# A change to a kernel

A Trainium2 kernel in Tile. Each change is traced through the code before it is run; then its result is given, and at the end why.

## The inputs

From the reference program:

~~~python
D_MODEL = 1024
BATCH = 1
SEQ = 512
DEPTH = 2
CHUNK = 64
Q_BLOCK = 128
N_MIXERS = 2
N_RET_LAYERS = (DEPTH + 1) // 2
N_DIFF_LAYERS = DEPTH // 2
MIX_WIDTH = D_MODEL
MEM_LEN = 256
MEM_HEADS = 4
MEM_HEAD_DIM = 64
MEM_WIDTH = MEM_HEADS * MEM_HEAD_DIM
MAIN_WIDTH = MIX_WIDTH - MEM_WIDTH
RET_HEADS = 6
RET_V_DIM = MAIN_WIDTH // RET_HEADS
RET_QK_DIM = RET_V_DIM // 2
DIFF_HEADS = 6
DIFF_HEAD_DIM = MAIN_WIDTH // (2 * DIFF_HEADS)
DIFF_V_DIM = 2 * DIFF_HEAD_DIM
IN_WIDTH = 3 * MAIN_WIDTH + MEM_WIDTH
FFN_DIM = -(-8 * D_MODEL // (3 * 256)) * 256
EPS = 1e-6
kernel_name = 'hybrid_retention_diffattn_block'
_drawn_inputs = setup_inputs
def setup_inputs(seed: int = 0) -> dict:
    key = jax.random.key(seed)
    ks = jax.random.split(key, 24)
    n = jax.random.normal
    f = jnp.float32
    def gain(k, shape):
        return 1.0 + 0.02 * n(k, shape, f)
    return {
        'x': n(ks[0], (BATCH, SEQ, D_MODEL), f),
        'mem': n(ks[1], (BATCH, MEM_LEN, D_MODEL), f),
        'attn_norm_w': gain(ks[2], (DEPTH, D_MODEL)),
        'w_in': n(ks[3], (DEPTH, D_MODEL, IN_WIDTH), f) * D_MODEL ** -0.5,
        'w_out': n(ks[4], (DEPTH, MIX_WIDTH, D_MODEL), f) * MIX_WIDTH ** -0.5,
        'mem_norm_w': gain(ks[5], (D_MODEL,)),
        'w_mem_kv': n(ks[6], (DEPTH, D_MODEL, 2 * MEM_WIDTH), f) * D_MODEL ** -0.5,
        'mem_q_norm_w': gain(ks[7], (DEPTH, MEM_HEAD_DIM)),
        'mem_k_norm_w': gain(ks[8], (DEPTH, MEM_HEAD_DIM)),
        'ret_gn_w': gain(ks[9], (N_RET_LAYERS, RET_HEADS, RET_V_DIM)),
        'diff_q_norm_w': gain(ks[10], (N_DIFF_LAYERS, DIFF_HEAD_DIM)),
        'diff_k_norm_w': gain(ks[11], (N_DIFF_LAYERS, DIFF_HEAD_DIM)),
        'diff_lambda_q1': 0.1 * n(ks[12], (N_DIFF_LAYERS, DIFF_HEAD_DIM), f),
        'diff_lambda_k1': 0.1 * n(ks[13], (N_DIFF_LAYERS, DIFF_HEAD_DIM), f),
        'diff_lambda_q2': 0.1 * n(ks[14], (N_DIFF_LAYERS, DIFF_HEAD_DIM), f),
        'diff_lambda_k2': 0.1 * n(ks[15], (N_DIFF_LAYERS, DIFF_HEAD_DIM), f),
        'diff_subln_w': gain(ks[16], (N_DIFF_LAYERS, DIFF_V_DIM)),
        'ffn_norm_w': gain(ks[17], (DEPTH, D_MODEL)),
        'w_gate_up': n(ks[18], (DEPTH, D_MODEL, 2 * FFN_DIM), f) * D_MODEL ** -0.5,
        'w_down': n(ks[19], (DEPTH, FFN_DIM, D_MODEL), f) * FFN_DIM ** -0.5,
    }
def setup_inputs(seed=0):
    import zlib
    import numpy as np
    out = dict(_drawn_inputs(seed))
    spreads = {}
    factors = {'mem_norm_w': 8.0,
     'mem_q_norm_w': 8.0,
     'mem_k_norm_w': 8.0,
     'ret_gn_w': 4.634,
     'diff_q_norm_w': 5.833,
     'diff_k_norm_w': 6.27,
     'diff_lambda_q2': 200.0,
     'diff_subln_w': 109.597,
     'ffn_norm_w': 2.803,
     'diff_lambda_q1': 2.959}
    for name, (base, spread) in spreads.items():
        noise = np.random.default_rng([zlib.crc32(name.encode()), seed]).standard_normal(out[name].shape)
        drawn = base * np.exp(spread * noise) if base else spread * noise
        out[name] = __import__('jax').numpy.asarray(drawn.astype(out[name].dtype))
    for name, factor in factors.items():
        out[name] = (out[name] * factor).astype(out[name].dtype)
    return out
~~~

## The kernel

This version passes the check below. Parts that the changes do not touch are left out, as marked.

~~~python
import heapq
import math
from contextlib import ExitStack
import numpy as np
import concourse.bass as bass
import concourse.tile as tile
from concourse import mybir
from concourse._compat import with_exitstack
from concourse.masks import make_identity
F32 = mybir.dt.float32
F32R = mybir.dt.float32r
AF = mybir.ActivationFunctionType
ALU = mybir.AluOpType
AX = mybir.AxisListType
P = 128
D = 1024
T = 512
M = 256
KT = D // P
TT = T // P
DEPTH = 2
H = 6
HM = 4
DH = 64
MAIN = 768
FFN = 2816
NF = FFN // P
EPS = 1e-6
LAM_INIT = 0.8 - 0.6 * math.exp(-0.3)
SUBS = ((0, 8), (8, 16), (16, 22))
CW = 1024
C_ATT, C_FFN, C_MEM = 0, 16, 32
C_MQ, C_MK, C_GN, C_DQ, C_DK, C_SUB, C_LAM = 40, 42, 44, 50, 51, 52, 53
NPAR = C_LAM + 4 * DH
def in_blocks(layer):
    r = lambda a, n: list(range(a, a + n))
    if layer == 0:
        out = [("v1", r(1280, 256) + r(2304, 256)), ("v0", r(768, 512))]
        for p in range(3):
            out += [(f"q{p}", r(p * P, P)), (f"k{p}", r(384 + p * P, P))]
        out += [(f"g{h}", r(1536 + h * P, P)) for h in range(H)]
    else:
        q0, q1, q2 = [(f"qk{p}", r(p * 256, 256) + r(768 + p * 256, 256)) for p in range(3)]
        v0, v1, qc = ("v0", r(1536, 512)), ("v1", r(2048, 256)), ("qc", r(2304, 256))
        out = [q0, v0, qc, q1, q2, v1]
    return out
KV_AT = (2, 0)
def chunk_specs():
    specs = []
    r = lambda a, n: list(range(a, a + n))
    for l in range(DEPTH):
        for j, (name, cols) in enumerate(in_blocks(l)):
            if j == KV_AT[l]:
                for i in range(4):
                    specs.append((("kv", l, i), "w_mem_kv", l, i * 256, 2, r(0, 512)))
            n = len(cols) // P
            for i in range(n):
                specs.append((("in", l, name, i), "w_in", l, i * (D // n), KT // n, cols))
        for d in range(KT):
            specs.append((("out", l, d), "w_out", l, 0, KT, r(d * P, P)))
        for s, (f0, f1) in enumerate(SUBS):
            for f in range(f0, f1):
                for u in range(2):
                    specs.append((("gu", l, f, u), "w_gate_up", l, 0, KT, r(u * FFN + f * P, P)))
            for d in range(KT):
                specs.append((("down", l, s, d), "w_down", l, f0 * P, f1 - f0, r(d * P, P)))
    return specs
SPECS = chunk_specs()
INDEX = {s[0]: i for i, s in enumerate(SPECS)}
DELAY = {("pe", "act"): 0.20, ("pe", "dve"): 0.20, ("act", "pe"): 0.23, ("act", "dve"): 0.14,
         ("act", "pool"): 0.17, ("dve", "pe"): 0.20, ("dve", "act"): 0.13, ("dve", "pool"): 0.16,
         ("pool", "pe"): 0.20, ("pool", "dve"): 0.06, ("pool", "act"): 0.08}
EARLY = 0.3
def region(ap):
    step = ap.ap[0][0]
    lo = ap.offset % step
    return ap.tensor.name, lo, lo + 1 + sum(s * (n - 1) for s, n in ap.ap[1:])
def free_size(ap):
    n = 1
    for d in ap.shape[1:]:
        n *= d
    return n
class Weave:
    def __init__(self):
        self.n, self.q = 0, []
        self.clock = {"pe": 0.0, "dve": 0.0, "act": 0.0, "pool": 0.0, "dma": 0.0}
        self.written = {}
        self.floor = self.last = self.cur = 0.0
    @property
    def t(self):
        return self.clock["pe"]
    def add(self, gen, delay=0.0):
        heapq.heappush(self.q, (self.t + delay, self.n, gen))
        self.n += 1
    def run(self, engine, us, outs, ins):
        start = max(self.clock[engine], self.floor)
        for ap in ins + outs:
            name, lo, hi = region(ap)
            for a, b, end, by in self.written.get(name, ()):
                if a < hi and lo < b and by != engine:
                    start = max(start, end + DELAY.get((by, engine), 0.0))
        end = self.clock[engine] = start + us
        for ap in outs:
            name, lo, hi = region(ap)
            w = [z for z in self.written.get(name, ()) if z[0] < lo or z[1] > hi]
            self.written[name] = w + [(lo, hi, end, engine)]
        self.last = end
        self.cur = max(self.cur, end + 0.2)
    def backlog(self):
        return max(self.clock["dve"], self.clock["act"]) - self.t
    def step(self):
        due, _, gen = heapq.heappop(self.q)
        self.clock["pe"] = max(self.t, due - EARLY)
        self.cur = 0.0
        try:
            delay = next(gen)
        except StopIteration:
            return
        due = max(self.t, self.cur) if delay is None else self.t + delay
        heapq.heappush(self.q, (due, self.n, gen))
        self.n += 1
    def pump(self):
        while self.q and self.q[0][0] <= self.t + EARLY:
            self.step()
    def until(self, cond):
        for _ in range(100000):
            if cond():
                return
            self.step()
        raise RuntimeError("the side streams wait for each other")
class Engine:
    def __init__(self, weave, name, engine):
        self.weave, self.name, self.engine = weave, name, engine
    def __getattr__(self, op):
        call = getattr(self.engine, op)
        def go(out, *args, **kw):
            named = [v for k, v in kw.items() if isinstance(v, bass.AP) and k != "accum_out"]
            ins = [v for v in args if isinstance(v, bass.AP)] + named
            outs = [out] + [v for k, v in kw.items() if k == "accum_out"]
            n = free_size(ins[0] if op == "tensor_reduce" else out)
            if self.name == "pe":
                us = max(0.107, n * 0.000417) * (1 if ins[0].dtype == F32R or op == "transpose" else 4)
            elif self.name == "act":
                us = 0.09 + 0.00084 * n + 0.19 * ("accum_out" in kw)
            elif self.name == "pool":
                us = 0.3 + 0.165 * n if kw.get("op") == ALU.pow else 0.17 + 0.0021 * n
            elif self.name == "dma":
                us = n * P * 4 / 360e3
            else:
                us = 0.07 + 0.00104 * n + 0.06 * any(free_size(v) == 1 and n > 1 for v in ins[1:])
            self.weave.run(self.name, us, outs, ins)
            return call(out, *args, **kw)
        return go
@with_exitstack
def body(ctx: ExitStack, tc: tile.TileContext, x_d, mem_d, w_d, par_d, dec_d, ali_d, out_d):
    nc = tc.nc
    const = ctx.enter_context(tc.tile_pool(name="const", bufs=1))
    sb = ctx.enter_context(tc.tile_pool(name="sb", bufs=1))
    ps = ctx.enter_context(tc.tile_pool(name="ps", bufs=1, space=bass.MemoryType.PSUM))
    W = Weave()
    V, A, G = Engine(W, "dve", nc.vector), Engine(W, "act", nc.scalar), Engine(W, "pool", nc.gpsimd)
    TE, DMA = Engine(W, "pe", nc.tensor), Engine(W, "dma", nc.sync)
    uid = [0]
    def nm(s):
        uid[0] += 1
        return f"{s}_{uid[0]}"
    def page(tag, shape, bufs, dt=F32):
        return sb.tile(shape, dt, tag=tag, name=nm(tag), bufs=bufs)
    CAP = {"wk": 12, "qk": 16, "zo": 6, "tab": 3, "ps": 8, "acc": 4, "o": 2}
    free = dict(CAP)
    banks = [0.0] * CAP["ps"]
    def need(tag, n, also=None):
        W.until(lambda: free[tag] >= n and (also is None or free[also] >= n))
        for z in (tag, also) if also else (tag,):
            free[z] -= n
    def take(**tags):
        while any(free[tag] < n for tag, n in tags.items()):
            yield 0.5
        for tag, n in tags.items():
            free[tag] -= n
    def give(tag, n):
        free[tag] += n
        if tag == "ps":
            for _ in range(n):
                heapq.heappush(banks, W.last)
    def wk(shape, dt=F32):
        return page("wk", shape, CAP["wk"] + 1, dt)
    def qk(shape, dt=F32R):
        return page("qk", shape, CAP["qk"], dt)
    def zo(shape, dt=F32):
        return page("zo", shape, CAP["zo"], dt)
    def tab(shape):
        return page("tab", shape, 3)
    def small(n):
        return page("sm", [P, n], 24)
    def bank():
        b = ps.tile([P, 512], F32, tag="ps", name=nm("ps"), bufs=CAP["ps"])
        W.written[region(b[:, :])[0]] = [(0, 512, heapq.heappop(banks), "dve")]
        return b
    def acc():
        need("ps", 1, "acc")
        return bank()
    def f(ap):
        return ap.bitcast(F32)
    ident = const.tile([P, P], F32, name="ident")
    make_identity(nc, ident)
    ones = const.tile([P, P], F32, name="ones")
    nc.vector.memset(ones, 1.0)
    mhalf = const.tile([P, 16], F32, name="mhalf")
    nc.vector.memset(mhalf, -0.5)
    mvH = const.tile([P, 2, HM, P], F32R, name="mvH")
    mvL = const.tile([P, 2, HM, P], F32R, name="mvL")
    nc.gpsimd.memset(f(mvH), 0.0)
    nc.gpsimd.memset(f(mvL), 0.0)
    mkH = const.tile([P, 2, M], F32R, name="mkH")
    mkL = const.tile([P, 2, M], F32R, name="mkL")
    xT = [const.tile([P, T], F32, name=f"xT{k}") for k in range(KT)]
    par = const.tile([P, NPAR], F32, name="par")
    der = const.tile([P, 8], F32, name="der")
    def col(c):
        return par[:, c:c + 1]
    def mm3(out, a, b, start, stop):
        (aH, aL), (bH, bL) = a, b
        TE.matmul(out, lhsT=aH, rhs=bH, start=start, stop=False)
        TE.matmul(out, lhsT=aH, rhs=bL, start=False, stop=False)
        TE.matmul(out, lhsT=aL, rhs=bH, start=False, stop=stop)
    def transpose(out, src):
        TE.transpose(out, src, ident)
    def split_h(dH, src, scale=None):
        if scale is None:
            A.activation(dH, src, AF.Copy)
        else:
            A.activation(dH, src, AF.Copy, scale=scale)
    def split_l(dH, dL, src, scale=None):
        if scale is None:
            V.tensor_tensor(dL, src, f(dH), op=ALU.subtract)
        else:
            V.scalar_tensor_tensor(dL, src, scale, f(dH), op0=ALU.mult, op1=ALU.subtract)
    def split(dH, dL, src, scale=None):
        split_h(dH, src, scale)
        split_l(dH, dL, src, scale)
    def split_later(*parts):
        for dH, _, *src in parts:
            split_h(dH, *src)
        yield
        for p in parts:
            split_l(*p)
    def power(dst, src, n):
        G.tensor_tensor(dst, src, mhalf[:, :n], op=ALU.pow)
    loaded, staged = {}, {}
    def stage_load(i):
        if i in loaded or i >= len(SPECS):
            return
        n = SPECS[i][4] * len(SPECS[i][5])
        raw = page("wr", [P, CW], 3)
        parts = 2 if i < 4 else 1
        cuts = [slice(j * n // parts, (j + 1) * n // parts) for j in range(parts)]
        for s in cuts:
            DMA.dma_start(raw[:, s], w_d[i][:, s])
        loaded[i] = raw, cuts, n
    def stage(i):
        if i in staged or i >= len(SPECS):
            return
        stage_load(i)
        raw, cuts, n = loaded[i]
        W.floor = W.t
        wH = page("wh", [P, CW], 3, F32R)
        wL = page("wl", [P, CW], 3, F32R)
        for s in cuts:
            split_h(wH[:, s], raw[:, s])
            if SPECS[i][0][0] == "in" and SPECS[i][0][1] == 1:
                G.tensor_tensor(wL[:, s], raw[:, s], f(wH[:, s]), op=ALU.subtract)
            else:
                split_l(wH[:, s], wL[:, s], raw[:, s])
        W.floor = 0.0
        staged[i] = [t[:, :n].rearrange("p (k n) -> p k n", k=SPECS[i][4]) for t in (wH, wL)]
    def chunk(*key):
        i = INDEX[key]
        for j in range(3 if i > 3 else 1):
            stage(i + j)
        return staged.pop(i)
    def xw_page():
        return page("xw", [P, T], 2 * KT, F32R)
    def add_square(sq_sum, s, first):
        if first:
            A.activation(sq_sum, s, AF.Square)
        else:
            sq = tab([P, T])[:, :sq_sum.shape[1]]
            A.activation(sq, s, AF.Square)
            G.tensor_tensor(sq_sum, sq_sum, sq, op=ALU.add)
    def sum_squares(srcs, ntok):
        sq_sum = tab([P, T])[:, :ntok]
        for k, s in enumerate(srcs):
            add_square(sq_sum, s, k == 0)
        return sq_sum
    class Norm:
        pass
    def token_norm(srcs, ntok, out, bc=False, sq_sum=None):
        n = ntok // P
        if sq_sum is None:
            sq_sum = sum_squares(srcs, ntok)
        yield
        yield from take(ps=1)
        pr = bank()
        for t in range(n):
            TE.matmul(pr[:, t:t + 1], lhsT=sq_sum[:, t * P:(t + 1) * P], rhs=ones[:, 0:1], start=True, stop=True)
        m, e, r = [page("r", [P, TT], 8)[:, :n] for _ in range(3)]
        V.tensor_scalar(m, pr[:, :n], 1.0 / D, EPS, op0=ALU.mult, op1=ALU.add)
        V.tensor_scalar(e, m, EPS, None, op0=ALU.mult)
        power(r, m, n)
        give("ps", 1)
        out.m, out.em, out.r = m, e, r
        if bc:
            yield from take(wk=1)
            diag = wk([P, T])
            for t in range(TT):
                V.tensor_scalar(diag[:, t * P:(t + 1) * P], ident, r[:, t:t + 1], None, op0=ALU.mult)
            yield
            give("wk", 1)
            yield from take(ps=1)
            pb = bank()
            TE.matmul(pb, lhsT=ones, rhs=diag, start=True, stop=True)
            out.bc = tab([P, T])
            A.activation(out.bc, pb, AF.Copy)
            give("ps", 1)
    def norm_x(c, bc=False):
        xw = []
        for k in range(KT):
            h_, l_ = xw_page(), xw_page()
            split(h_, l_, xT[k], scale=col(c + k))
            xw.append((h_, l_))
        nrm = Norm()
        W.add(token_norm(xT, T, nrm, bc))
        W.pump()
        return xw, nrm
    def first_norm(c, nrm):
        xw, sq_sum = [], tab([P, T])
        def before(i):
            for k in (2 * i, 2 * i + 1):
                h_, l_ = xw_page(), xw_page()
                split(h_, l_, xT[k], scale=col(c + k))
                xw.append((h_, l_))
            for k in (2 * i, 2 * i + 1):
                add_square(sq_sum, xT[k], k == 0)
            if i == 3:
                W.add(token_norm(None, T, nrm, sq_sum=sq_sum))
        return xw, before
    def tok_block(layer, name, xw, evac, before=lambda i: None):
        accs = []
        for i in range(4):
            before(i)
            wH, wL = chunk("in", layer, name, i)
            for t in range(TT):
                ts = slice(t * P, (t + 1) * P)
                if i == 0:
                    accs.append(acc())
                for kk in range(2):
                    k = 2 * i + kk
                    mm3(accs[t], (xw[k][0][:, ts], xw[k][1][:, ts]), (wH[:, kk, :], wL[:, kk, :]), k == 0, k == KT - 1)
                if i == 3:
                    evac(t, accs[t])
                W.pump()
    def tok_block_half(layer, name, xw, evac):
        ws = [chunk("in", layer, name, i) for i in range(2)]
        for t in range(TT):
            a = acc()
            ts = slice(t * P, (t + 1) * P)
            for k in range(KT):
                w = ws[k // 4]
                mm3(a[:, :256], (xw[k][0][:, ts], xw[k][1][:, ts]), (w[0][:, k % 4, :], w[1][:, k % 4, :]), k == 0, k == KT - 1)
                if k == KT - 1:
                    evac(t, a[:, :256])
                if k % 4 == 3:
                    W.pump()
    def feat_tile(a, w, acts, first=True, last=True):
        for i, (k, act) in enumerate(acts):
            mm3(a, (w[0][:, k, :], w[1][:, k, :]), act, first and i == 0, last and i == len(acts) - 1)
            W.pump()
    def group_norm(src, em, groups, dst):
        n = groups * DH
        sq = wk([P, n])
        A.activation(sq, src, AF.Square)
        ms = small(groups)
        V.tensor_reduce(ms, sq.rearrange("p (g d) -> p g d", d=DH), axis=AX.X, op=ALU.add)
        mt, q = small(groups), small(groups)
        V.tensor_scalar(mt, ms, 1.0 / DH, em, op0=ALU.mult, op1=ALU.add)
        power(q, mt, groups)
        yield
        V.tensor_tensor(dst.rearrange("p (g d) -> p g d", d=DH), src.rearrange("p (g d) -> p g d", d=DH),
                                q.unsqueeze(2).to_broadcast([P, groups, DH]), op=ALU.mult)
    def head_norm(z, po, em):
        sq = wk([P, TT, P])
        A.activation(sq, po.rearrange("p (t e) -> p t e", t=TT), AF.Square)
        ms, mt, q = small(TT), small(TT), small(TT)
        V.tensor_reduce(ms, sq, axis=AX.X, op=ALU.add)
        V.scalar_tensor_tensor(mt, ms, 1.0 / P, em, op0=ALU.mult, op1=ALU.add)
        power(q, mt, TT)
        yield
        V.tensor_tensor(z, po.rearrange("p (t e) -> p t e", t=TT), q.unsqueeze(2).to_broadcast([P, TT, P]), op=ALU.mult)
    def mem_load(layer):
        if layer == 0:
            free["qk"] -= 8
            hs, ls = [[qk([P, 2, M]) for _ in range(4)] for _ in range(2)]
        else:
            hs, ls = [[page("v", [P, 3, M], 8, F32R) for _ in range(3)] for _ in range(2)]
        raws = [zo([P, 2, M]) for _ in range(4)]
        n = 2 if layer == 0 else 3
        wm = [(hs[k // n][:, k % n, :], ls[k // n][:, k % n, :]) for k in range(KT)]
        srcs = [raws[k // 2][:, k % 2, :] for k in range(KT)]
        def load(kp):
            DMA.dma_start(raws[kp], mem_d[kp])
        def prepare(kp):
            for k in (2 * kp, 2 * kp + 1):
                split(*wm[k], srcs[k], scale=col(C_MEM + k))
        return wm, srcs, load, prepare
    def mem_kv(layer, mem, before=lambda i: None):
        wm, srcs, load, prepare = mem
        need("ps", 2, "o")
        accs = [bank() for _ in range(2)]
        for i in range(4):
            before(i)
            wH, wL = chunk("kv", layer, i)
            for m in range(2):
                ms = slice(m * P, (m + 1) * P)
# ... lines 425 to 428 left out
        if layer == 0:
            give("qk", 8)
        mem_norm = Norm()
        W.add(mem_side(layer, accs, srcs, mem_norm), 1.0)
        return mem_norm
    def mem_side(layer, accs, srcs, nrm):
        for m in range(2):
            for par_ in range(2):
                src = accs[m][:, 256:512].rearrange("p (a b d) -> p a b d", a=2, b=2)[:, :, par_, :]
                o = slice(par_ * DH, (par_ + 1) * DH)
                dH, dL = [z[:, m].rearrange("p (a b) d -> p a b d", b=2)[:, :, par_, o] for z in (mvH, mvL)]
                split(dH, dL, src)
        yield from token_norm(srcs, M, nrm)
        yield from take(wk=2)
        mkn = []
        for m in range(2):
            mkn.append(wk([P, 256]))
            yield from group_norm(accs[m][:, :256], nrm.em[:, m:m + 1], 4, mkn[m])
        give("ps", 2)
        give("o", 2)
        yield
        for m in range(2):
            yield from take(ps=1)
            pt = bank()
            for hp in range(2):
# ... lines 454 to 458 left out
        give("wk", 2)
        nrm.done = True
    def qc_evac(layer, t, a, nrm, qcs):
        while not hasattr(nrm, "r"):
            yield 1.0
        yield from take(wk=1)
        qn = wk([P, 256])
        yield from group_norm(a, nrm.em[:, t:t + 1], 4, qn)
        give("ps", 1)
        give("acc", 1)
        yield
        yield from take(ps=1)
        pt = bank()
        for hp in range(2):
            transpose(pt[:, hp * P:(hp + 1) * P], qn[:, hp * P:(hp + 1) * P])
        ts = slice(t * P, (t + 1) * P)
        yield from split_later((qcs[0][:, :, ts], qcs[1][:, :, ts], pt[:, :256].rearrange("p (a b) -> p a b", a=2),
                                der[:, layer:layer + 1]))
        give("wk", 1)
        give("ps", 1)
        qcs[2].append(t)
    def qc_pages():
        return page("qc", [P, 2, T], 2, F32R), page("qc", [P, 2, T], 2, F32R), []
    def mem_attention(qcs, mem_norm, opage, done, pages):
        while len(qcs[2]) < TT or not hasattr(mem_norm, "done"):
            yield 1.0
        yield
        for hp in range(2):
            yield from take(ps=1, o=1)
            po = bank()
            for par_ in range(2):
                rows = slice(par_ * DH, (par_ + 1) * DH)
                hm = 2 * hp + par_
                yield from take(wk=6)
                pts = [wk([P, 2, M]) for _ in range(2)]
                sums, rs = small(4), small(4)
                yield from take(ps=2)
                scs = [bank(), bank()]
                for t in range(TT):
                    mm3(scs[t // 2][:, t % 2 * M:(t % 2 + 1) * M], (qcs[0][rows, hp, t * P:(t + 1) * P], qcs[1][rows, hp, t * P:(t + 1) * P]),
                        (mkH[rows, hp, :], mkL[rows, hp, :]), True, True)
                for tp in range(2):
                    mn = small(2)
# ... lines 502 to 523 left out
                for m in range(2):
                    mm3(po, (mvH[:, m, hm, :], mvL[:, m, hm, :]), parts[m], par_ == 0 and m == 0, par_ == 1 and m == 1)
                give("wk", 6)
            yield from pages()
# ... lines 528 to 530 left out
            give("o", 1)
            done.append((oH, oL))
    def transpose_head(z):
        tb = bank()
        for t in range(TT):
            transpose(tb[:, t * P:(t + 1) * P], z[:, t, :])
        return tb
    def retention_layer(layer, xw, nrm, mem, before):
        vt = [(page("v", [P, MAIN], 8, F32R), page("v", [P, MAIN], 8, F32R)) for _ in range(TT)]
        qcs = qc_pages()
        oT, om, sg = {}, [], {}
        r2 = page("r", [P, TT], 8)
        def evac_v1(t, a):
            split(vt[t][0][:, 512:], vt[t][1][:, 512:], a[:, :256])
            W.add(qc_evac(layer, t, a[:, 256:512], nrm, qcs))
# ... lines 546 to 548 left out
        def evac_v0(t, a):
            split(vt[t][0][:, :512], vt[t][1][:, :512], a)
            give("ps", 1)
            give("acc", 1)
        tok_block(layer, "v0", xw, evac_v0)
        mem_norm = mem_kv(layer, mem, mem[3])
        W.until(lambda: hasattr(nrm, "r"))
        V.tensor_tensor(r2, nrm.r, nrm.r, op=ALU.mult)
        diag = wk([P, T])
        for t in range(TT):
            V.tensor_scalar(diag[:, t * P:(t + 1) * P], ident, nrm.r[:, t:t + 1], None, op0=ALU.mult)
        need("ps", 1)
        pb = bank()
        TE.matmul(pb, lhsT=ones, rhs=diag, start=True, stop=True)
        give("ps", 1)
        need("tab", 1)
        rb = tab([P, T])
        A.activation(rb, pb, AF.Copy)
        pairs = set()
        def qk_proj(p):
            res = []
            for c in "qk":
                a = acc()
                feat_tile(a, chunk("in", layer, f"{c}{p}", 0), list(enumerate(xw)))
                W.until(lambda: free["qk"] >= 7)
                need("qk", 2)
                pairs.add(f"{c}{p}")
                h_, l_ = qk([P, T]), qk([P, T])
                split(h_, l_, a)
                give("ps", 1)
                give("acc", 1)
                res.append((h_, l_))
            return res
        def attend(h, qh, kh):
            rows = slice((h % 2) * DH, (h % 2 + 1) * DH)
            yield from take(tab=1, qk=5)
            dec = tab([P, T])
            DMA.dma_start(dec, dec_d[h])
            big = [(qk([P, T]), qk([P, T])) for _ in range(2)]
            mid = qk([P, 2, 2 * P])
            place = [(big[0][0], big[0][1]), (big[1][0][:, :3 * P], big[1][1][:, :3 * P]),
                     (mid[:, 0, :], mid[:, 1, :]), (big[1][0][:, 3 * P:], big[1][1][:, 3 * P:])]
            sds = []
            yield from take(wk=4)
            for t in range(TT):
                n = T - t * P
                yield from take(ps=1)
                sc = bank()
                js = slice(t * P, (t + 1) * P)
                mm3(sc[:, :n], (kh[0][rows, js], kh[1][rows, js]), (qh[0][rows, t * P:], qh[1][rows, t * P:]), True, True)
                sds.append(wk([P, T])[:, :n])
                V.scalar_tensor_tensor(sds[t], sc[:, :n], r2[:, t:t + 1], dec[:, :n], op0=ALU.mult, op1=ALU.mult)
                give("ps", 1)
# ... lines 602 to 604 left out
                if t == 1:
                    yield
            give("tab", 1)
            if h % 2:
                give("qk", 4)
# ... lines 610 to 613 left out
            yield
            yield from take(ps=1, wk=1)
            po = bank()
            es = slice(h * P, (h + 1) * P)
# ... lines 618 to 623 left out
            yield
            yield from take(ps=1, zo=1)
            po = bank()
            for t in range(TT):
                transpose(po[:, t * P:(t + 1) * P], oe[:, t * P:(t + 1) * P])
            give("wk", 1)
            z = zo([P, TT, P])
            yield from head_norm(z, po, nrm.em)
            give("ps", 1)
            yield
            while h not in sg:
                yield 1.0
            yield from out_pages()
            yield from take(ps=1)
            tb = transpose_head(z)
            y = sg[h]
# ... lines 640 to 643 left out
            oT[h] = (oH, oL)
            give("zo", 1)
            give("wk", 1)
        started = [0]
        def out_pages():
            while free["qk"] < (2 if started[0] == H else 7 if "k2" in pairs else 11):
                yield 0.5
            yield from take(qk=2)
        def lane(p, qh, kh):
            for h in (2 * p, 2 * p + 1):
                while started[0] < h or W.backlog() > 4.0:
                    yield 0.5
                W.add(attend(h, qh, kh))
                yield 1.0
# ... lines 658 to 673 left out
    def diff_layer(layer, xw, nrm, mem_norm):
# ... lines 675 to 679 left out
        def evac_v0(t, a):
            W.until(lambda: hasattr(nrm, "r"))
            split(vt[t][0][:, :512], vt[t][1][:, :512], a, scale=nrm.r[:, t:t + 1])
            give("ps", 1)
            give("acc", 1)
            vready[0].add(t)
        def evac_v1(t, a):
            W.until(lambda: hasattr(nrm, "r"))
            split(vt[t][0][:, 512:], vt[t][1][:, 512:], a, scale=nrm.r[:, t:t + 1])
            give("ps", 1)
            give("acc", 1)
            vready[1].add(t)
# ... lines 692 to 710 left out
        def qk_proj(p):
            res, ready = [], []
            def evac(t, a):
                if t == 0:
                    need("qk", 8)
                    res.extend((qk([P, T]), qk([P, T])) for _ in range(4))
                W.add(evac_qk(res, t, a, ready))
            tok_block(layer, f"qk{p}", xw, evac)
            W.add(lane(p, res, ready))
        def unit(h, a, qT, kT, st):
# ... lines 721 to 739 left out
            for c in range(2):
                V.tensor_tensor_reduce(pr[c], scs[c][:, :n], st["ali"][:, T - n:], scale=1.0, scalar=3.0e38,
                                       op0=ALU.add, op1=ALU.min, accum_out=mn[:, c:c + 1])
                dst = st["s0"][:, a:a + 1] if c == 0 else s1[:, 0:1]
                A.activation(pr[c], pr[c], AF.Exp, bias=mn[:, c:c + 1], scale=-1.0, accum_out=dst)
            give("ps", 2)
            st["started"] = a + 1
            if a == TT - 1:
                give("tab", 1)
            yield
            V.reciprocal(s1[:, 1:2], s1[:, 0:1])
            V.scalar_tensor_tensor(rho, st["s0"][:, a:a + 1], lam, s1[:, 1:2], op0=ALU.mult, op1=ALU.mult)
            V.scalar_tensor_tensor(pr[0], pr[1], rho, pr[0], op0=ALU.mult, op1=ALU.add)
            st["done"].add(a)
            if a % 2 == 0:
                return
            yield
            while a - 1 not in st["done"]:
                yield 0.5
            yield from take(ps=u + 1)
            parts = []
            for i in range(u + 1):
                pt = bank()
                w = 0
                for b in (2 * i, 2 * i + 1):
                    for t in (a - 1, a):
                        if b <= t:
                            transpose(pt[:, w:w + P], st["p"][t][:, b * P:(b + 1) * P])
                            w += P
                parts.append((pt, w))
            parts = [(wk([P, T], F32R)[:, :w], wk([P, T], F32R)[:, :w], pt[:, :w]) for pt, w in parts]
            yield from split_later(*parts)
            give("ps", u + 1)
            yield
            while st["av"] != u or a not in vready[h // 4]:
                yield 0.5
            if u == 0:
                yield from take(ps=1, o=1)
                st["po"] = bank()
            st["av"] += 1
            po = st["po"]
            for b in range(a + 1):
                lo = P if b == a else 0
                w = b % 2 * 2 * P
                part = [z[:, w:w + 2 * P - lo] for z in parts[b // 2][:2]]
                mm3(po[:, (a - 1) * P + lo:(a + 1) * P], (vt[b][0][:, es], vt[b][1][:, es]), part, b == 0, b == a)
            give("wk", 2 * u + 2)
            if a < TT - 1:
                return
            yield from take(wk=1)
            oe = wk([P, T])
            A.activation(oe, po, AF.Copy)
            give("ps", 1)
            give("o", 1)
            yield
            yield from take(ps=1, zo=1, **({"qk": 2} if h < 4 else {}))
            po = bank()
            for t in range(TT):
                transpose(po[:, t * P:(t + 1) * P], oe[:, t * P:(t + 1) * P])
            give("wk", 1)
            es0 = small(TT)
            V.scalar_tensor_tensor(es0, st["s0"], EPS, st["s0"], op0=ALU.mult, op1=ALU.mult)
            z = zo([P, TT, P])
            yield from head_norm(z, po, es0)
            give("ps", 1)
            yield
            yield from take(ps=1)
            tb = transpose_head(z)
            o = qk if h < 4 else lambda s: xw_page()
            oH, oL = o([P, T]), o([P, T])
            yield from split_later((oH, oL, tb, subw))
            give("ps", 1)
            oT[h] = (oH, oL)
            give("zo", 1)
        lanes = []
        def lane(p, res, ready):
            while len(ready) < TT or len(lanes) < p:
                yield 1.0
            yield
            for i in range(2):
                yield from take(tab=1)
                st = {"ali": tab([P, T]), "s0": page("s0", [P, TT], 4), "av": 0, "started": 0, "p": {}, "done": set(),
                      "pages": [[], []]}
                DMA.dma_start(st["ali"], ali_d[2 * p + i])
                for a in range(TT):
                    while free["wk"] < 6 + 2 * (a // 2) or st["started"] < a or W.backlog() > 4.0:
                        yield 0.5
                    if a != 1:
                        yield from take(wk=2)
                        st["pages"][a // 2] += [wk([P, T]) for _ in range(2)]
                    W.add(unit(2 * p + i, a, res[i], res[2 + i], st))
                    yield 0.5
            lanes.append(p)
        W.add(mem_attention(qcs, mem_norm, lambda: zo([P, T], F32R), om, lambda: take(zo=2)))
        for name, _ in in_blocks(layer):
            if name == "v0":
                tok_block(layer, name, xw, evac_v0)
            elif name == "v1":
                tok_block_half(layer, name, xw, evac_v1)
            elif name == "qc":
                tok_block_half(layer, name, xw, lambda t, a: W.add(qc_evac(layer, t, a, nrm, qcs)))
            else:
                qk_proj(int(name[2]))
        return oT, om
    def add_x(d, a, last):
        V.tensor_tensor(xT[d], a, xT[d], op=ALU.add)
        give("ps", 1)
        give("acc", 1)
        if last:
            DMA.dma_start(out_d[d], xT[d])
    def out_proj(layer, oT, om, early):
        late = [h for h in range(H) if h not in early]
        def acts(heads):
            W.until(lambda: all(h in oT for h in heads))
            return [(h, oT[h]) for h in heads]
        def mems():
            W.until(lambda: len(om) == 2)
            return [(H + i, om[i]) for i in range(2)]
        ws, accs = [], []
        for d in range(3):
            ws.append(chunk("out", layer, d))
            accs.append(acc())
            feat_tile(accs[d], ws[d], acts(early) + mems(), True, False)
        for d in range(3):
            feat_tile(accs[d], ws[d], acts(late), False, True)
            add_x(d, accs[d], False)
        for d in range(3, KT):
            w = chunk("out", layer, d)
            a = acc()
            feat_tile(a, w, acts(early) + mems() + acts(late))
            add_x(d, a, False)
        free.update(CAP)
    def swiglu(accs, rb):
        gu = [wk([P, T]), wk([P, T])]
        for u in range(2):
            V.tensor_tensor(gu[u], accs[u], rb, op=ALU.mult)
            give("ps", 1)
            give("acc", 1)
        A.activation(gu[0], gu[0], AF.Silu)
        G.tensor_tensor(gu[1], gu[0], gu[1], op=ALU.mult)
        yH, yL = qk([P, T]), qk([P, T])
        split(yH, yL, gu[1])
        return yH, yL
    def ffn(layer):
        xw, nrm = norm_x(C_FFN + 8 * layer, True)
        for s, (f0, f1) in enumerate(SUBS):
            ys, pending = [], []
            for f_ in range(f0, f1):
                accs = [acc(), acc()]
                for u in range(2):
                    feat_tile(accs[u], chunk("gu", layer, f_, u), list(enumerate(xw)))
                pending.append(accs)
                if not hasattr(nrm, "bc") and len(pending) < 2:
                    continue
                W.until(lambda: hasattr(nrm, "bc"))
                ys += [swiglu(accs, nrm.bc) for accs in pending]
                pending = []
            for d in range(KT):
                a = acc()
                feat_tile(a, chunk("down", layer, s, d), list(enumerate(ys)))
                add_x(d, a, layer == DEPTH - 1 and s == len(SUBS) - 1)
    warm = small(1)
    A.activation(warm, ones[:, 0:1], AF.Exp)
# ... lines 903 to 905 left out
    for _ in range(10):
        TE.matmul(pw[:, :P], lhsT=ones, rhs=ones, start=True, stop=True)
    give("ps", 1)
    for i in range(4):
        for k in (2 * i, 2 * i + 1):
            DMA.dma_start(xT[k], x_d[k])
        if i < 3:
            stage_load(i)
    prod = wk([P, 2 * DH])
    lsum, lexp = small(2), small(2)
# ... lines 916 to 918 left out
    A.activation(lexp, lsum, AF.Exp)
    V.tensor_scalar(der[:, 0:2], par[:, C_MQ:C_MQ + 2], -(DH ** -0.5), None, op0=ALU.mult)
    V.tensor_tensor(der[:, 2:3], lexp[:, 1:2], lexp[:, 0:1], op=ALU.subtract)
    V.tensor_scalar(der[:, 2:3], der[:, 2:3], -LAM_INIT, None, op0=ALU.add)
    V.tensor_scalar(der[:, 3:4], col(C_SUB), 1.0 - LAM_INIT, None, op0=ALU.mult)
    V.tensor_scalar(der[:, 4:5], col(C_DQ), -(DH ** -0.5), None, op0=ALU.mult)
    nrm = Norm()
    xw, before = first_norm(C_ATT, nrm)
# ... lines 927 to 933 left out
    xw, nrm = norm_x(C_ATT + 8)
    out_proj(1, *diff_layer(1, xw, nrm, mem_norm), [0, 1, 2, 3])
    ffn(1)
def tables():
    p = np.arange(P)[:, None]
    c = np.arange(T)[None, :]
    dec = np.zeros((H, P, T), np.float32)
    ali = np.zeros((H, P, T), np.float32)
    for h in range(H):
        g = np.log(1.0 - 2.0 ** (-5.0 - h))
# ... lines 944 to 946 left out
        b = slope * np.abs(p + 384 - c).astype(np.float32)
        ali[h] = np.where((p < 64) & (c >= 448), np.float32(1.0e38), b)
    return dec, ali
def lay_out(inp):
    x = np.ascontiguousarray(inp["x"][0].T).reshape(KT, P, T)
# ... lines 952 to 958 left out
    for l in range(DEPTH):
        par[:, C_ATT + 8 * l:C_ATT + 8 * l + 8] = inp["attn_norm_w"][l].reshape(KT, P).T
        par[:, C_FFN + 8 * l:C_FFN + 8 * l + 8] = inp["ffn_norm_w"][l].reshape(KT, P).T
        par[:, C_MQ + l] = np.tile(inp["mem_q_norm_w"][l], 2)
        par[:, C_MK + l] = np.tile(inp["mem_k_norm_w"][l], 2)
    par[:, C_MEM:C_MEM + 8] = inp["mem_norm_w"].reshape(KT, P).T
    par[:, C_GN:C_GN + H] = inp["ret_gn_w"][0].T
    par[:, C_DQ] = np.tile(inp["diff_q_norm_w"][0], 2)
    par[:, C_DK] = np.tile(inp["diff_k_norm_w"][0], 2)
    par[:, C_SUB] = inp["diff_subln_w"][0]
    lam = [inp[f"diff_lambda_{n}"][0] for n in ("q1", "k1", "q2", "k2")]
    par[:, C_LAM:] = np.broadcast_to(np.concatenate(lam)[None], (P, 4 * DH))
    return x, mem, w, par
def kernel(**inputs):
    import concourse.bacc as _bacc
    from concourse.bass_utils import run_bass_kernel_spmd as _run
    inp = {k: np.asarray(v) for k, v in inputs.items()}
    arrays = dict(zip(("x_t", "mem_t", "w_t", "par_t"), lay_out(inp)))
    arrays["dec_t"], arrays["ali_t"] = tables()
    nc = _bacc.Bacc("TRN2", target_bir_lowering=False, num_devices=1)
    aps = [nc.dram_tensor(k, a.shape, F32, kind="ExternalInput").ap() for k, a in arrays.items()]
    out = nc.dram_tensor("out_t", (KT, P, T), F32, kind="ExternalOutput").ap()
    with tile.TileContext(nc) as tc:
        body(tc, *aps, out)
    r = _run(nc, [arrays], core_ids=[0])
    y = np.asarray(r.results[0]["out_t"]).reshape(D, T)
    return np.ascontiguousarray(y.T).reshape(1, T, D)
~~~

## The check

Each version is built for the chip and then run in the instruction-level simulator with its race detector on. The run must end, and the outputs must be finite and agree with the reference within bounds. A version can fail by a data race, a semaphore race, a deadlock, NaN or inf, wrong values, a read of memory that it has not written, or a refusal by the build. The simulator fills memory that was never written with NaN and refuses most reads of bytes that still belong to an earlier tile. Tile gives a tile its slot at its first write; tiles of one tag take their slots in the order in which the code first writes them, while other ready work may be reordered; a deadlock over slots is found when the kernel is built.

## Change 1, to the kernel above

~~~diff
--- before.py
+++ after.py
@@ -98,7 +98,7 @@
             name, lo, hi = region(ap)
             for a, b, end, by in self.written.get(name, ()):
                 if a < hi and lo < b and by != engine:
-                    start = max(start, end + DELAY.get((by, engine), 0.0))
+                    start = max(start, end + DELAY.get((by, engine), 2.0))
         end = self.clock[engine] = start + us
         for ap in outs:
             name, lo, hi = region(ap)
@@ -148,6 +148,8 @@
                 us = n * P * 4 / 360e3
             else:
                 us = 0.07 + 0.00104 * n + 0.06 * any(free_size(v) == 1 and n > 1 for v in ins[1:])
+            if self.name == "dma":
+                self.weave.clock["dma"] = max(self.weave.clock["dma"], self.weave.t)
             self.weave.run(self.name, us, outs, ins)
             return call(out, *args, **kw)
         return go
@@ -192,7 +194,7 @@
     def tab(shape):
         return page("tab", shape, 3)
     def small(n):
-        return page("sm", [P, n], 24)
+        return page("sm", [P, n], 34)
     def bank():
         b = ps.tile([P, 512], F32, tag="ps", name=nm("ps"), bufs=CAP["ps"])
         W.written[region(b[:, :])[0]] = [(0, 512, heapq.heappop(banks), "dve")]
@@ -274,10 +276,13 @@
                 split_l(wH[:, s], wL[:, s], raw[:, s])
         W.floor = 0.0
         staged[i] = [t[:, :n].rearrange("p (k n) -> p k n", k=SPECS[i][4]) for t in (wH, wL)]
-    def chunk(*key):
+    def chunk(*key, ahead=2):
         i = INDEX[key]
-        for j in range(3 if i > 3 else 1):
+        for j in range(ahead + 1 if i > 3 else 1):
             stage(i + j)
+        top = max(staged)
+        for j in range(top + 1, top + 3):
+            stage_load(j)
         return staged.pop(i)
     def xw_page():
         return page("xw", [P, T], 2 * KT, F32R)
@@ -295,15 +300,19 @@
         return sq_sum
     class Norm:
         pass
-    def token_norm(srcs, ntok, out, bc=False, sq_sum=None):
+    def token_norm(srcs, ntok, out, bc=False, sq_sum=None, after=lambda: None):
         n = ntok // P
         if sq_sum is None:
+            yield from take(tab=2)
             sq_sum = sum_squares(srcs, ntok)
+        give("tab", 1)
+        after()
         yield
         yield from take(ps=1)
         pr = bank()
         for t in range(n):
             TE.matmul(pr[:, t:t + 1], lhsT=sq_sum[:, t * P:(t + 1) * P], rhs=ones[:, 0:1], start=True, stop=True)
+        give("tab", 1)
         m, e, r = [page("r", [P, TT], 8)[:, :n] for _ in range(3)]
         V.tensor_scalar(m, pr[:, :n], 1.0 / D, EPS, op0=ALU.mult, op1=ALU.add)
         V.tensor_scalar(e, m, EPS, None, op0=ALU.mult)
@@ -316,10 +325,10 @@
             for t in range(TT):
                 V.tensor_scalar(diag[:, t * P:(t + 1) * P], ident, r[:, t:t + 1], None, op0=ALU.mult)
             yield
-            give("wk", 1)
-            yield from take(ps=1)
+            yield from take(ps=1, tab=1)
             pb = bank()
             TE.matmul(pb, lhsT=ones, rhs=diag, start=True, stop=True)
+            give("wk", 1)
             out.bc = tab([P, T])
             A.activation(out.bc, pb, AF.Copy)
             give("ps", 1)
@@ -335,6 +344,7 @@
         return xw, nrm
     def first_norm(c, nrm):
         xw, sq_sum = [], tab([P, T])
+        free["tab"] -= 2
         def before(i):
             for k in (2 * i, 2 * i + 1):
                 h_, l_ = xw_page(), xw_page()
@@ -404,6 +414,7 @@
         else:
             hs, ls = [[page("v", [P, 3, M], 8, F32R) for _ in range(3)] for _ in range(2)]
         raws = [zo([P, 2, M]) for _ in range(4)]
+        free["zo"] -= 4
         n = 2 if layer == 0 else 3
         wm = [(hs[k // n][:, k % n, :], ls[k // n][:, k % n, :]) for k in range(KT)]
         srcs = [raws[k // 2][:, k % 2, :] for k in range(KT)]
@@ -438,7 +449,7 @@
                 o = slice(par_ * DH, (par_ + 1) * DH)
                 dH, dL = [z[:, m].rearrange("p (a b) d -> p a b d", b=2)[:, :, par_, o] for z in (mvH, mvL)]
                 split(dH, dL, src)
-        yield from token_norm(srcs, M, nrm)
+        yield from token_norm(srcs, M, nrm, after=lambda: give("zo", 4))
         yield from take(wk=2)
         mkn = []
         for m in range(2):
@@ -584,6 +595,7 @@
             yield from take(tab=1, qk=5)
             dec = tab([P, T])
             DMA.dma_start(dec, dec_d[h])
+            yield 3.0
             big = [(qk([P, T]), qk([P, T])) for _ in range(2)]
             mid = qk([P, 2, 2 * P])
             place = [(big[0][0], big[0][1]), (big[1][0][:, :3 * P], big[1][1][:, :3 * P]),
@@ -803,6 +815,8 @@
             yield from head_norm(z, po, es0)
             give("ps", 1)
             yield
+            while h >= 4 and not projected:
+                yield 0.5
             yield from take(ps=1)
             tb = transpose_head(z)
             o = qk if h < 4 else lambda s: xw_page()
@@ -811,19 +825,21 @@
             give("ps", 1)
             oT[h] = (oH, oL)
             give("zo", 1)
-        lanes = []
+        lanes, projected = [], []
         def lane(p, res, ready):
             while len(ready) < TT or len(lanes) < p:
                 yield 1.0
             yield
             for i in range(2):
                 yield from take(tab=1)
-                st = {"ali": tab([P, T]), "s0": page("s0", [P, TT], 4), "av": 0, "started": 0, "p": {}, "done": set(),
+                st = {"ali": tab([P, T]), "s0": page("s0", [P, TT], 6), "av": 0, "started": 0, "p": {}, "done": set(),
                       "pages": [[], []]}
                 DMA.dma_start(st["ali"], ali_d[2 * p + i])
                 for a in range(TT):
                     while free["wk"] < 6 + 2 * (a // 2) or st["started"] < a or W.backlog() > 4.0:
                         yield 0.5
+                    if a == 0 and i == 0:
+                        yield 3.0
                     if a != 1:
                         yield from take(wk=2)
                         st["pages"][a // 2] += [wk([P, T]) for _ in range(2)]
@@ -840,6 +856,7 @@
                 tok_block_half(layer, name, xw, lambda t, a: W.add(qc_evac(layer, t, a, nrm, qcs)))
             else:
                 qk_proj(int(name[2]))
+        projected.append(True)
         return oT, om
     def add_x(d, a, last):
         V.tensor_tensor(xT[d], a, xT[d], op=ALU.add)
@@ -857,12 +874,13 @@
             return [(H + i, om[i]) for i in range(2)]
         ws, accs = [], []
         for d in range(3):
-            ws.append(chunk("out", layer, d))
+            ws.append(chunk("out", layer, d, ahead=2 - d))
             accs.append(acc())
             feat_tile(accs[d], ws[d], acts(early) + mems(), True, False)
         for d in range(3):
             feat_tile(accs[d], ws[d], acts(late), False, True)
             add_x(d, accs[d], False)
+            stage(INDEX["out", layer, d] + 3)
         for d in range(3, KT):
             w = chunk("out", layer, d)
             a = acc()
@@ -978,7 +996,7 @@
     nc = _bacc.Bacc("TRN2", target_bir_lowering=False, num_devices=1)
     aps = [nc.dram_tensor(k, a.shape, F32, kind="ExternalInput").ap() for k, a in arrays.items()]
     out = nc.dram_tensor("out_t", (KT, P, T), F32, kind="ExternalOutput").ap()
-    with tile.TileContext(nc) as tc:
+    with tile.TileContext(nc) as tc, tc.manual_schedule():
         body(tc, *aps, out)
     r = _run(nc, [arrays], core_ids=[0])
     y = np.asarray(r.results[0]["out_t"]).reshape(D, T)
~~~

### Trace

1. The hunks, in order.
   - `run`: the default delay for unlisted engine pairs goes from 0.0 to 2.0. Python model only.
   - `Engine.go`: the modelled "dma" clock is pulled up to the PE clock.
   - `small`: tag "sm" goes from 24 to 34 slots of `[P, n]`.
   - `chunk`: gains `ahead=2`, and after staging calls `stage_load` for the two chunks above `max(staged)` (tag "wr", 3 slots).
   - `token_norm`, `first_norm`: "tab" and "wk" are counted, and an `after` hook is added.
   - `mem_load`, `mem_side`: `free["zo"] -= 4`, given back through `after`.
   - `attend`, `lane`: `yield 3.0`; tag "s0" goes from 4 to 6.
   - `unit`: heads 4 and 5 wait for `projected` before `xw_page()`.
   - `out_proj`: `ahead=2 - d`, and an explicit `stage(... + 3)`.
   - `kernel`: `tc.manual_schedule()` wraps the body.

2. Model hunks. `W.clock`, `DELAY` and the yields decide only when a generator is stepped, so they move program order and no operand. A pair absent from `DELAY`, such as ("dma","pe"), now costs 2.0. Tile still supplies the semaphores, so no data dependence is lost.

3. `manual_schedule()`. The name says that the written order is kept instead of being rebuilt by priority. The Trainium skill does not say how it works. The weaker reading is enough here: each engine runs its instructions in written order. What matters next is a tile whose first write precedes, in that order, the last read of the tile whose slot it must take.

4. "wr": can the prefetch outrun the raw reads? At `chunk` i > 3, chunks i..i+2 are staged, so their raw reads are written already. Loads i+3 and i+4 take the slots of raw i and i+1. For i = 0, only 0 is staged and loads 1 and 2 exist already. For i = 1, load 3 takes raw 0's slot after its split. `max(staged)` always sees at least i. This closes: three slots suffice.

5. "wh"/"wl", 3 slots, in `tok_block`. At the call for i, stages i, i+1, i+2 are live, and i+2 takes the slot of i-1. All matmuls on i-1 were written in the preceding trip. Outside `out_proj`, `feat_tile` callers take one chunk at a time in the same way. Closed by three live pages at most.

6. d=0 covers out0, out1, out2, of which only out2 is new. d=1 with `ahead=1` covers 1 and 2, and d=2 with `ahead=0` covers 2. Three chunks are held. After the late tile of d=0, `stage(INDEX["out", layer, d] + 3)` stages out3 into out0's slot, whose last reader was just written. d=1 and d=2 follow alike. `chunk` 3 then finds 3, 4 and 5 staged. This closes, with exactly three live.

7. `tok_block_half` also holds several chunks: `ws = [chunk("in", layer, name, i) for i in range(2)]`, with the default `ahead=2`. Take layer 1, "qc", and call its first chunk index c.
   - The preceding v0 chunk 3 (index c-1) staged c and c+1.
   - `chunk` c stages c+2 (q1 chunk 0) into the slot of c-1, whose reads are written. Live: c, c+1, c+2.
   - `chunk` c+1 runs `stage(i + j)` for c+1, c+2, c+3. c+3 (q1 chunk 1) is new, so it needs a fourth "wh" and "wl" page.
   - No matmul of c is written yet. The loop `for t in range(TT)` reads `ws[0]` for k=0..3 in every t, last at t=3, k=3. c+1 and c+2 are also still unread.
   Four tiles must be live in three slots at that point of the written order.

8. Does it matter, or does the ACT queue merely stall? The first write of c+3 is `split_h(wH[:, s], raw[:, s])` on ScalarE, waiting for the release of chunk c, so for the PE matmul at t=3, k=3. The `wL` write for "in" of layer 1 is `G.tensor_tensor(wL..., op=ALU.subtract)`, so GpSimd stalls too. The Trainium skill's PSUM page says ScalarE, VectorE and GpSimdE queues are strict FIFO, so everything written later on ACT and Pool stays behind.

9. Does PE need any such later work before t=3, k=3? After t=0, `evac` adds `qc_evac`, and `W.pump()` runs after each k of 3 and 7. `qc_evac` writes `A.activation(sq, src, AF.Square)`, then a reduce, then `power` on Pool, the DVE product, and then PE transposes of `qn`.
   - By the weave's figures: Square about 0.3 us, reduce 0.34, `power` with 4 groups about 0.96, product about 0.4, plus delays; 3 to 4 us altogether.
   - One t is 24 matmuls of 0.107, about 2.6 us. From the end of t=0 to t=3, k=3 is about 6.4 us, with a pump every 1.3 us.
   So, absent a large modelled backlog, the transposes of t=0 are written before the last read of chunk c. PE issues matmuls in program order, so it waits for `qn`, which waits for Square and `power`, which sit behind writes waiting for PE. The q0 units, whose Exp also runs on ACT and whose transposes run on PE, give further such edges. If written order is kept globally, the cycle needs none of this: the release of c lies after the write that needs it.

10. Was this shape harmless before? Without the manual schedule, ready matmuls of c could move ahead of the blocked stage, so the four-page overlap resolved itself. That escape is what the last hunk removes. Layer 1 "v1" repeats it: its second `chunk` stages out1 into v1 chunk 0's slot.

11. "tab": `first_norm` takes 2 of 3; `token_norm` gives one after the squares and one after the matmul. With `bc`, one more is taken before `out.bc`, and the `diag` page of "wk" is now given after its matmul. `out_proj` resets counts with `free.update(CAP)`. After the FFN, 2 remain, enough for `take(tab=2)`. No fault is seen.

12. "zo": 4 of 6 are held until `sum_squares` is written, then given. The reads of `srcs` are all written by `after()`; the raw reads in `prepare` come before `mem_side`. Part of `mem_kv` is left out, but `W.add(mem_side...)` follows its loop. Closed.

13. `projected`: heads 4 and 5 take `xw_page()`, a tag with 16 slots all held by `xw`. They now wait until the in-blocks are written, and `out_proj` reads `acts(late)` only afterwards, stepping the streams with `W.until`. `chunk` stages in v1 wait for no head. Closed. "s0" 6 and "sm" 34 only add small pages; SBUF growth is at most a few KiB by padding, and the full total cannot be formed with lines left out.

14. Weighing. No operand becomes illegal, and every read keeps its producer. The accounting hunks are sound where printed. The fault met first is in layer 1, "qc": a fourth "wh"/"wl" page is demanded while all three slots have later readers, and the written order is now fixed. It is certain under global written order and very likely under per-engine order. The forecast is a slot deadlock found at the build. The remaining doubt is what `manual_schedule` permits.

Verdict before the run: it deadlocks (chance of passing: 24 in 100).

### Result

The version deadlocked.

~~~text
DeadlockException: Deadlock detected!
Tile wh_1093_5333 (needed by I-5335, InstActivation from kernel.py::154) is waiting for a slot of tag 'wh' of pool 'sb' (bufs=3); all of that tag's slots are held by wh_1044_5128, wh_1056_5189, wh_1090_5327.
Tile wr_1143_5564 (needed by I-5565, InstDMACopy from kernel.py::154) is waiting for a slot of tag 'wr' of pool 'sb' (bufs=3); all of that tag's slots are held by wr_1058_5193, wr_1092_5331, wr_1095_5337.
If the tiles on a line above must be live at the same time, raise bufs= for their tag or give some of them another tag.
  line 999, in kernel: with tile.TileContext(nc) as tc, tc.manual_schedule():
~~~

## Trying a fix

Step 7 found it: wh_1093_5333 is the fourth page, wanted while wh_1044_5128, wh_1056_5189 and wh_1090_5327 fill bufs=3. wr_1143_5564 is stuck behind its unfinished split. The second chunk call must look one ahead; this also mends layer 1 "v1".

~~~diff
--- before.py
+++ after.py
@@ -372,5 +372,5 @@
                 W.pump()
     def tok_block_half(layer, name, xw, evac):
-        ws = [chunk("in", layer, name, i) for i in range(2)]
+        ws = [chunk("in", layer, name, i, ahead=2 - i) for i in range(2)]
         for t in range(TT):
             a = acc()
~~~

With c the first chunk, both calls now leave only c, c+1 and c+2 staged, three pages in three slots. Chunk c+3 is staged by the next block, after every matmul on c is written. Raw loads stop at c+4, within three "wr" slots, and no space is added. After "v1", out_proj starts with the same three-page count. The risk is another slot cycle in written order, in left-out lines or in "sm", hidden by this one. Chance of passing: 77 in 100.

The patched version passed the check.

The run confirms the count: with `ahead=2 - i` the kernel builds and passes in the simulator; the patched version was not run on a chip. The patch cures the fault for the check and keeps every hunk of the change. It gives up staging the fourth chunk before the block's matmuls. Both users of the loop, layer 1 "qc" and "v1", are mended together; no other printed place needs it. The forecast's hidden second cycle did not appear.

## Why change 1 failed

The rule that decides the case is that, under the fixed order, a tag may have no more live tiles than its `bufs=` where the read that would free a slot waits, directly or through other engines, for the write that needs the slot or for work queued behind it. It comes from the build's message and from the code: the first write of the fourth page is written before the first matmul on the chunk whose slot it needs.

The same loop stands in the kernel that passed without `tc.manual_schedule()`. There the scheduler could likely let ready matmuls go ahead of the blocked stage.

On a chip. The build stops while the instructions are being ordered, so no program exists and nothing reaches a chip.

The trace in hindsight. Step 7 decided it, and the run of the patched version bears it out.

Two details are false. Step 7: "(index c-1) staged c and c+1". The call for c-2 had already staged c, and only c+1 was new. Step 9: "product about 0.4". The formula gives 0.07 + 0.00104 × 256 = 0.336. Neither carries the finding.

Step 3 guessed at `manual_schedule`, and step 9 relied on modelled timing. The results settle that this overlap cannot be ordered under the written order.

Step 4's "wr" count holds; the message's line on that tag is a consequence.

To carry over. When a change fixes the schedule to the written order, recount the live pages at every caller that collects several prefetched chunks before using the first, counting the look-ahead of the last call as well, against the tag's `bufs`.
